# A change to a kernel

A Trainium2 kernel in raw Bass. Each change is traced through the code before it is run; then its result is given, and at the end why.

## The inputs

From the reference program:

~~~python
D_MODEL = 1024
BATCH = 1
SEQ = 512
DEPTH = 2
DEC_BATCH = 8
DEC_SEQ = 4
PAST_LEN = 1024
PAGE_SIZE = 128
M_HEADS = 4
M_HEAD_DIM = D_MODEL // 8
M_WIDTH = M_HEADS * M_HEAD_DIM
CONV_WIDTH = 4
M_CHUNK = 64
A_HEAD_DIM = 64
A_HEADS = (D_MODEL // 2) // A_HEAD_DIM
A_KV_HEADS = A_HEADS // 2
A_GROUP = A_HEADS // A_KV_HEADS
A_WIDTH = A_HEADS * A_HEAD_DIM
A_KV_WIDTH = A_KV_HEADS * A_HEAD_DIM
IDX_HEADS = 8
IDX_DIM = 64
TOPK_MAX = 256
Q_BLOCK = 128
ROPE_THETA = 10000.0
D_FF = ((8 * D_MODEL // 3 + 255) // 256) * 256
NORM_EPS = 1e-6
PROJ_SPLITS = (M_WIDTH, M_WIDTH, M_WIDTH, M_WIDTH, M_HEADS, M_HEADS,
               A_WIDTH, A_KV_WIDTH, A_KV_WIDTH, IDX_HEADS * IDX_DIM, IDX_DIM, IDX_HEADS)
D_IN = sum(PROJ_SPLITS)
MIX_WIDTH = M_WIDTH + A_WIDTH
kernel_name = "hybrid_mlstm_dsa_decoder_step"
_drawn_inputs = setup_inputs
def setup_inputs(seed: int = 0) -> dict:
    key = jax.random.key(seed)
    ks = jax.random.split(key, 24)
    n_pages = PAST_LEN // PAGE_SIZE
    n_used = DEC_BATCH * n_pages
    n_pool = n_used + n_used // 4
    def nrm(k, shape, scale=1.0):
        return scale * jax.random.normal(k, shape, jnp.float32)
    page_table = jax.random.permutation(ks[5], n_pool)[:n_used].reshape(DEC_BATCH, n_pages).astype(jnp.int32)
    b_gate = jnp.concatenate([nrm(ks[13], (DEPTH, M_HEADS), 0.1),
                              3.0 + nrm(ks[14], (DEPTH, M_HEADS), 0.5)], axis=-1)
    return {
        "x_prompt": nrm(ks[0], (BATCH, SEQ, D_MODEL)),
        "x_sample": nrm(ks[1], (DEC_BATCH, DEC_SEQ, D_MODEL)),
        "cache_k": nrm(ks[2], (DEPTH, n_pool, PAGE_SIZE, A_KV_HEADS, A_HEAD_DIM)),
        "cache_v": nrm(ks[3], (DEPTH, n_pool, PAGE_SIZE, A_KV_HEADS, A_HEAD_DIM)),
        "cache_kidx": nrm(ks[4], (DEPTH, n_pool, PAGE_SIZE, IDX_DIM)),
        "page_table": page_table,
        "state_C": nrm(ks[6], (DEPTH, DEC_BATCH, M_HEADS, M_HEAD_DIM, M_HEAD_DIM), 0.1),
        "state_n": nrm(ks[7], (DEPTH, DEC_BATCH, M_HEADS, M_HEAD_DIM), 0.1),
        "state_m": nrm(ks[8], (DEPTH, DEC_BATCH, M_HEADS)),
        "state_conv": nrm(ks[9], (DEPTH, DEC_BATCH, CONV_WIDTH - 1, 2 * M_WIDTH)),
        "g_mix": 1.0 + nrm(ks[10], (DEPTH, D_MODEL), 0.1),
        "w_in": nrm(ks[11], (DEPTH, D_MODEL, D_IN), D_MODEL ** -0.5),
        "conv_w": nrm(ks[12], (DEPTH, CONV_WIDTH, 2 * M_WIDTH), CONV_WIDTH ** -0.5),
        "b_gate": b_gate,
        "g_mout": 1.0 + nrm(ks[15], (DEPTH, M_WIDTH), 0.1),
        "g_q": 1.0 + nrm(ks[16], (DEPTH, A_HEAD_DIM), 0.1),
        "g_k": 1.0 + nrm(ks[17], (DEPTH, A_HEAD_DIM), 0.1),
        "w_out": nrm(ks[18], (DEPTH, MIX_WIDTH, D_MODEL), MIX_WIDTH ** -0.5),
        "g_ffn": 1.0 + nrm(ks[19], (DEPTH, D_MODEL), 0.1),
        "w_gate_up": nrm(ks[20], (DEPTH, D_MODEL, 2 * D_FF), D_MODEL ** -0.5),
        "w_down": nrm(ks[21], (DEPTH, D_FF, D_MODEL), D_FF ** -0.5),
    }
def setup_inputs(seed=0):
    import zlib
    import numpy as np
    out = dict(_drawn_inputs(seed))
    spreads = {}
    factors = {'g_q': 2.869}
    for name, (base, spread) in spreads.items():
        noise = np.random.default_rng([zlib.crc32(name.encode()), seed]).standard_normal(out[name].shape)
        drawn = base * np.exp(spread * noise) if base else spread * noise
        out[name] = __import__('jax').numpy.asarray(drawn.astype(out[name].dtype))
    for name, factor in factors.items():
        out[name] = (out[name] * factor).astype(out[name].dtype)
    return out
~~~

## The kernel

This version passes the check below. Parts that the changes do not touch are left out, as marked.

~~~python
from contextlib import ExitStack
import concourse.bass as bass
from concourse import mybir
F32 = mybir.dt.float32
F32R = mybir.dt.float32r
I32 = mybir.dt.int32
ACT = mybir.ActivationFunctionType
ALU = mybir.AluOpType
AX = mybir.AxisListType
P = 128
D = 1024
KT = D // P
SEQ = 512
DB, DT = 8, 4
NS = DB * DT
T = SEQ + NS
HALF = T // 2
DEPTH = 2
PAGE = 128
PAGES = 8
PAST = PAGE * PAGES
CONV_ROW = 568
POOL = DB * PAGES * 5 // 4
MH = 4
KVH, QH, IH, HD = 4, 8, 8, 64
DFF = 2816
FT = DFF // P
EPS = 1e-6
NEG = -1e30
# ... lines 30 to 36 stand in the diff
MQ, MK, MV, MO, MI, AQ, AK, IQ, IK = 0, 512, 1024, 1536, 2048, 2056, 2568, 3080, 3592
SLABS = ([("small", 0, 80)]
         + [("tok", c, 512) for c in (IQ, AQ, AK, MV, MO)]
         + [("conv", MQ, 512), ("conv", MK, 512)]
         + [("out", 0, 512), ("out", 512, 512)] + [("ffn", 256 * j, 256) for j in range(FT // 2)]
         + [("down", P * j, P) for j in range(KT)])
CONV0 = 1 + 5 * 5
OUT0 = CONV0 + 8
FFN0 = OUT0 + 8
DOWN0 = FFN0 + 2 * FT
SLOTS = {"small": 1, "tok": 5, "conv": 4, "out": 4, "ffn": 4, "down": 1}
CHUNK0 = 1
FEAT0 = CHUNK0 + 5 * KT
def slots_before(i):
    return sum(SLOTS[kind] for kind, _, _ in SLABS[:i])
STORES = 2 + DB + 1 + 2
# ... lines 53 to 59 left out
def build(nc, A, O):
    ctx = ExitStack()
    with ctx:
        def sb(name, cols, rows=P, dt=F32):
            return ctx.enter_context(nc.sbuf_tensor(name, [rows, cols], dt))
        layer_semaphores = []
        def sem(name, layer=True):
            s = ctx.enter_context(nc.semaphore(name))
            if layer:
                layer_semaphores.append(s)
# ... lines 70 to 78 left out
        s_vpage_in0 = sem("vpage_in0")
# ... lines 80 to 89 left out
        s_out_done = sem("out_done")
# ... lines 91 to 103 left out
        s_stored = sem("stored")
# ... lines 105 to 110 left out
        s_kt_turned = sem("kt_turned")
# ... lines 112 to 156 left out
        s_c_sum = sem("c_sum")
# ... lines 158 to 166 left out
        s_kt_copied = sem("kt_copied")
# ... lines 168 to 170 left out
        s_s_ptc = sem("s_ptc")
# ... lines 172 to 201 left out
        s_s_num = sem("s_num")
# ... lines 203 to 206 left out
        s_num = sem("num")
        s_s_turned = sem("s_turned")
# ... lines 209 to 212 left out
        s_a_turned = sem("a_turned")
# ... lines 214 to 239 left out
        pages = sb("pages", DB * PAGES, 1, I32)
        with ExitStack() as mixing:
            ring, proj, xn, cq, qk2, R4 = (mixing.enter_context(nc.sbuf_tensor(name, [P, cols], F32)) for name, cols in (
                ("ring", 2 * 4096),
                ("proj", 13860),
                ("xn", KT * T),
                ("cq", KT * T),
                ("qk2", KT * T),
                ("R4", 4224)))
        ring_low, h_high, x_high, x_low, w_split_even, w_split_odd = (ctx.enter_context(nc.sbuf_tensor(name, [P, cols], F32R)) for name, cols in (
# ... lines 250 to 259 left out
        sqv = cq[:, :].rearrange("p (k t) -> p k t", k=KT)
# ... lines 261 to 263 left out
        def conv_row(m):
            buf, at = conv_place(m)
            return buf[:, at:at + CONV_ROW]
        def conv_samples(m):
            buf, at = conv_place(m)
            return buf[:, at + 3 + SEQ:at + 571].rearrange("p (b c) -> p b c", b=DB)[:, :, 0:DT]
        g80 = proj[:, 0:400].rearrange("p (t c) -> p t c", t=5)
        qi = proj[:, 400:3600].rearrange("p (t h d) -> p t h d", t=5, h=10)
        qk = proj[:, 3600:7440].rearrange("p (t h d) -> p t h d", t=5, h=12)
        va = proj[:, 7440:8720].rearrange("p (t c) -> p t c", t=5)
        mv = proj[:, 8720:11300].rearrange("p (t h c) -> p t h c", t=5, h=MH)
        mo = proj[:, 11300:13860].rearrange("p (t c) -> p t c", t=5)
        hid = proj[:, 0:FT * T].rearrange("p (f t) -> p f t", f=FT)
        htok = proj[:, 400:2960].rearrange("p (t h d) -> p t h d", t=5, h=MH)
        kw = xn[:, 0:2560].rearrange("p (t h d) -> p t h d", t=5, h=MH)
# ... lines 279 to 285 stand in the diff
        gr = ([rawr[0:MH, T * r:T * r + T] for r in range(3)]
              + [proj[0:MH, 8720 + T * r:8720 + T * r + T] for r in range(4)])
        rm, ra = pen[0:MH, 0:T], pen[0:MH, T:2 * T]
        relu_p = R4[:, 0:1024].rearrange("p (s c) -> p s c", s=2)
        relu_s = R4[:, 0:2 * KEYS].rearrange("p (g c) -> p g c", g=2)
        ki_pages = R4[:, 2400:3424].rearrange("p (s g d) -> p s g d", s=2, g=PAGES)
        wx = R4[0:NS, 3500:3756]
        sd = [buf.rearrange("p (s t) -> p s t", s=4) for buf in (R4[:, 0:2048], ring[:, 4096:6144])]
        dtmp = R4[:, 2048:3072].rearrange("p (s t) -> p s t", s=2)
        ct = R4[:, 3072:4096].rearrange("p (s t) -> p s t", s=2)
        kmask = R4[0:NS, 3072:4096]
        wP = small[:, 0:32].rearrange("p (t h) -> p t h", t=4)
        wS = small[:, 32:96].rearrange("p (g c) -> p g c", g=2)
        qiTs = small[0:HD, 96:352].rearrange("p (b c) -> p b c", b=DB)
        kiTs = small[0:HD, 352:384]
# ... lines 301 to 320 left out
        s_pt = [buf.rearrange("p (g c) -> p g c", g=9) for buf in (proj[:, 11824:12976], rawr[:, 0:1152])]
        s_value = (ps(7)[:, 0:256], ps(0)[:, 0:256])
        s_logit = (psum[:, 0:KEYS], psum[:, 3 * 512 - NS:3 * 512 - NS + KEYS])
        small_ss = rawr[:, 1024:1084].rearrange("p (t h) -> p t h", t=5)
        m0T = tiny[0:MH, 0:8]
        bgate = tiny[0:MH, 8:10]
        mrow = tiny[0:MH, 46:55]
        winter = tiny[0:MH, 10:42]
        decT = tiny[0:8, 42:46]
        acol = gcols[:, 0:60].rearrange("p (t q h) -> p t q h", t=5, q=3)
        def logit_parts(g, turned):
            c = NS * g
            return ((s_logit[g][:, c:c + 512], turned[:, :, 0:512]), (s_logit[g][:, c + 512:c + PAST], turned[:, :, 512:PAST]),
                    (s_logit[g][:, PAST * (1 - g):PAST * (1 - g) + NS], kTnew))
        def halves_of(buf):
# ... lines 336 to 342 stand in the diff
        def v_pages(b):
            return V_PLACE[b].rearrange("p (g c) -> p g c", g=PAGES)
        k_in = (s_kpage_in0, s_kpage_in1, s_kpage_in2, s_kpage_in3, s_kpage_in4, s_kpage_in5, s_kpage_in6, s_kpage_in7)
        v_in = (s_vpage_in0, s_vpage_in1, s_vpage_in2, s_vpage_in3, s_vpage_in4, s_vpage_in5, s_vpage_in6, s_vpage_in7)
        def sig(f):
            return rawr[:, T * (f % 2):T * (f % 2) + T].rearrange("p (h t) -> p h t", h=2)
        def w_part(f, part):
            w = (w_split_even if f % 2 == 0 else w_split_odd)[:, 2048 * part:2048 * part + 2048]
            return w.rearrange("p (k u c) -> p k u c", k=KT, u=2)
        xh = x_high[:, :].rearrange("p (k t) -> p k t", k=KT)
        xl = x_low[:, :].rearrange("p (k t) -> p k t", k=KT)
        rstd_ffn = pen[:, 0:T]
        hh = h_high[:, 0:FT * T].rearrange("p (f t) -> p f t", f=FT)
        def hid_low(f):
            buf, c = (x_high, T * f) if f < 8 else (x_low, T * (f - 8)) if f < 16 else (w_split_odd, T * (f - 16))
            return buf[:, c:c + T]
        def down_part(c, part):
            at = 512 * (c % 8) + 256 * part
            return w_split_even[:, at:at + 256]
        CHUNKS = FT // 2
        def slab_view(i):
# ... lines 364 to 367 left out
            return ring[:, base:base + nk * cols].rearrange("p (k n) -> p k n", k=nk)
# ... lines 369 to 375 left out
        def chunk_high(s, k):
            at = (11300 if s < 4 else 400) + 512 * (k % 4)
            return h_high[:, at:at + 512]
        def feature_high(m):
            at = 400 + 1024 * (m % 3)
            return h_high[:, at:at + 1024].rearrange("p (k n) -> p k n", k=KT)
# ... lines 382 to 386 left out
        def sync_layer(block, l):
            @block.sync
            def _(sp):
                w_in, w_out, w_gu, w_down = (A[n][bass.ds(l, 1), :, :] for n in ("w_in", "w_out", "w_gate_up", "w_down"))
                lay = bass.ds(l, 1)
                sp.dma_start(vec[0:32, :], A["conv_w"][lay, :, :].rearrange("a j (m p) -> (a j m) p", p=P)).then_inc(s_vec_in, 16)
                sp.dma_start(vec[32:40, :], A["g_mix"][lay, :].rearrange("a (k p) -> (a k) p", p=P)).then_inc(s_vec_in, 16)
                sp.dma_start(vec[40:48, :], A["g_ffn"][lay, :].rearrange("a (k p) -> (a k) p", p=P)).then_inc(s_vec_in, 16)
                sp.dma_start(vec[48:80, :], A["state_n"][lay, :, :, :].rearrange("a b h d -> (a b h) d")).then_inc(s_vec_in, 16)
                sp.dma_start(R4[0:24, 3072:4096], A["state_conv"][lay, :, :, :].rearrange("a b j c -> (a b j) c")).then_inc(s_vec_in, 16)
                def load_slab(i):
# ... lines 398 to 400 left out
                    if i >= 2:
                        sp.wait_ge(s_out_done, slots_before(i - 1))
# ... lines 403 to 411 left out
                def page(i):
                    return bass.ds(l * POOL + sp.value_load(pages[0:1, i:i + 1], min_val=0, max_val=POOL - 1), 1)
                def load_index_keys(b):
                    for g in range(PAGES):
                        src = A["cache_kidx"][page(b * PAGES + g), :, :].rearrange("a p d -> p (a d)")
# ... lines 417 to 419 left out
                sp.dma_start(pen[0:MH, 0:2 * T], A["gate_rows"][:, :]).then_inc(s_gate_in, 16)
                sp.dma_start(m0T, A["state_m"][lay, :, :].rearrange("a b h -> h (a b)"), allow_slow_non_contiguous=True).then_inc(s_gate_in, 16)
                sp.dma_start(bgate[:, 0:1], A["b_gate"][lay, 0:MH].rearrange("a h -> h a"), allow_slow_non_contiguous=True).then_inc(s_gate_in, 16)
                sp.dma_start(bgate[:, 1:2], A["b_gate"][lay, MH:2 * MH].rearrange("a h -> h a"), allow_slow_non_contiguous=True).then_inc(s_gate_in, 16)
                sp.dma_start(gqk[:, 0:HD], A["g_q"][lay, :].partition_broadcast(P).rearrange("p a n -> p (a n)")).then_inc(s_gate_in, 16)
                sp.dma_start(gqk[:, HD:2 * HD], A["g_k"][lay, :].partition_broadcast(P).rearrange("p a n -> p (a n)")).then_inc(s_gate_in, 16)
                sp.dma_start(gmout[:, :], A["g_mout"][lay, :].partition_broadcast(P).rearrange("p a n -> p (a n)")).then_inc(s_gate_in, 16)
# ... lines 427 to 436 left out
                load_slab(4)
                load_slab(5)
                for b in range(2, DB):
                    sp.wait_ge(s_kiturn, 2 * b - 2)
                    load_index_keys(b)
                    if b == 4:
                        load_slab(6)
                load_slab(7)
                sp.wait_ge(s_out_free, 1 + 5 * 3)
                sp.dma_start(O["v_p"][lay, 0, :, :, :].rearrange("a (t p) h d -> p (a t) (h d)", p=P), va[:, 0:4, :]).then_inc(s_kv_stored, 16)
                sp.dma_start(O["v_s"][lay, :, :, :, :].rearrange("a b t h d -> (a b t) (h d)"), va[0:NS, 4, :]).then_inc(s_kv_stored, 16)
                sp.wait_ge(s_qk_ready, 1)
                sp.dma_start(O["k_p"][lay, 0, :, :, :].rearrange("a (t p) h d -> p (a t) (h d)", p=P), qk[:, 0:4, 8:12, :].rearrange("p t h d -> p t (h d)")).then_inc(s_kv_stored, 16)
                sp.dma_start(O["k_s"][lay, :, :, :, :].rearrange("a b t h d -> (a b t) (h d)"), qk[0:NS, 4, 8:12, :].rearrange("p h d -> p (h d)")).then_inc(s_kv_stored, 16)
# ... lines 451 to 474 stand in the diff
                sp.wait_ge(s_n_new, 1)
                sp.dma_start(O["n_s"][lay, :, :, :].rearrange("a b h d -> (a b) (h d)"), nrow).then_inc(s_stored, 16)
                sp.wait_ge(s_c_copied, 1)
                sp.dma_start(O["C_p"][lay, 0, :, :, :].rearrange("a h v d -> v (a h) d"), c_end.rearrange("p (h d) -> p h d", h=MH)).then_inc(s_stored, 16)
                sp.dma_start(O["n_p"][lay, 0, :, :].rearrange("a h d -> a (h d)"), n_end).then_inc(s_stored, 16)
# ... lines 480 to 502 stand in the diff
                load_slab(9)
                for i in range(10, len(SLABS)):
                    load_slab(i)
        def pool_layer(block, l):
            @block.gpsimd
            def _(pool):
                def cast_chunk(s, k):
                    if k == 0:
                        slab_arrived(pool, 1 + s)
                    if s == 4 and k == 0:
                        pool.wait_ge(s_idx_turned, 6)
                        pool.wait_ge(s_kidx_stored, 16 * 2)
                    if k >= 4:
                        pool.wait_ge(s_w_used, 7 * s + k - 3)
                    elif k == 3 and 1 <= s < 4:
                        pool.wait_ge(s_out_done, 1 + 5 * s)
# ... lines 519 to 521 left out
                def cast_feature(m):
# ... lines 523 to 526 left out
                    elif m == 1:
                        pool.wait_ge(s_out_done, CONV0)
                    elif m >= 3:
                        pool.wait_ge(s_out_done, CONV0 + m - 2)
# ... lines 531 to 541 left out
                def copy_tails(m):
                    pool.wait_ge(s_out_free, CONV0 + m + 1)
# ... lines 544 to 564 left out
                for m in range(8):
                    low_feature(m)
                    if m == 2:
                        pool.wait_ge(s_out_free, CONV0)
# ... lines 569 to 578 left out
                    pool.tensor_tensor(kmask.rearrange("p (b d) -> p b d", b=DB), kw[0:NS, 4, h, :].unsqueeze(1).broadcast_to([NS, DB, P]),
                                       const("blk", NS).unsqueeze(2).broadcast_to([NS, DB, P]), ALU.mult).then_inc(s_kmask_ready, 1)
                pool.wait_ge(s_ktok_copied, 5)
                pool.wait_ge(s_cq_done, 8)
                mask_keys(0)
                pool.wait_ge(s_dec_copied, 1)
                for h in range(MH):
                    pool.tensor_tensor(c0[:, :, h, :], c0[:, :, h, :], dec_bc[:, DB * h:DB * h + DB].unsqueeze(2).broadcast_to([P, DB, P]), ALU.mult)\
                        .then_inc(s_c_decayed, 1)
                for n in range(4 * MH):
                    s = n % 4
                    pool.wait_ge(s_sd, n + 1)
                    blk = sd[n // 4 % 2][:, s, P * s:P * s + P]
                    pool.affine_select(out=blk, in_=blk, compare_op=ALU.is_ge, fill=0.0, base=0,
                                       pattern=[[1, P]], channel_multiplier=-1).then_inc(s_sd_masked, 1)
# ... lines 594 to 599 stand in the diff
                chain = [0]
                def step(ins):
                    chain[0] += 1
                    ins.then_inc(s_act_chain, 1)
                    act.wait_ge(s_act_chain, chain[0])
                def norm(squares, summed, rstd_ready, out):
                    for k in range(KT):
                        if squares is s_sq2:
                            act.wait_ge(s_out_free, OUT0 + k + 1)
                        act.activation(sqv[:, k, :], xv[:, k, :], ACT.Square).then_inc(squares, 1)
                    act.wait_ge(summed, 1)
                    step(act.activation(out, ps(4, 2).rearrange("p (h t) -> p h t", h=2)[:, :, 0:HALF], ACT.Ln,
                                        bias=eps[:, :], scale=1.0 / D))
                    act.activation(out, out, ACT.Exp, scale=-0.5).then_inc(rstd_ready, 1)
                def slot(n):
                    act.wait_ge(s_out_done, n + 1)
                    return ps(2 * (n % 2), 2)
                def token_tile(s, t, parts, func=ACT.Copy):
                    r = TILES[t][1]
                    act.wait_ge(s_out_done, 1 + 5 * s + t + 1)
# ... lines 620 to 630 left out
                def conv_silu(m):
                    act.wait_ge(s_conv_z, m + 1)
                    row, new = conv_row(m), conv_samples(m)
                    act.activation(row[:, 0:SEQ], row[:, 0:SEQ], ACT.Silu)
                    act.activation(row[:, SEQ:T].rearrange("p (b t) -> p b t", b=DB), new, ACT.Silu).then_inc(s_conv_silu, 1)
                def read_conv(m):
                    src = slot(CONV0 + m).rearrange("p (h t) -> p h t", h=2)
# ... lines 638 to 767 left out
                def head_squares(h, rows, tiles):
                    if rows == P and h >= 2:
                        act.wait_ge(s_head_squared, h - 1)
                    for t in tiles:
                        at = P * (4 * (h % 2) + t if rows == P else 8 + h)
                        ins = act.activation(rawr[0:rows, at:at + P], htok[0:rows, t, h, :], ACT.Square, accum_out=hss[0:rows, t, h:h + 1])
# ... lines 774 to 794 left out
                act.wait_ge(s_c_sum, 1)
                act.activation(c_end, ps(2), ACT.Copy)
                act.activation(n_end, ps(3)[0:1, :], ACT.Copy).then_inc(s_c_copied, 1)
                act.wait_ge(s_c_new, MH)
                act.wait_ge(s_stored, 16 * STORES)
                for h in range(MH):
                    act.wait_ge(s_mix_turned, h + 1)
                    act.activation(mixv[:, h, :], ps(2 * (h % 2), 2)[:, 0:T], ACT.Copy).then_inc(s_mix_copied, 1)
                def copy_keys(b):
                    for i in range(4):
                        act.wait_ge(s_kt_turned, 4 * b + i + 1)
                        if b >= 2 and i == 0:
                            act.wait_ge(s_s_log, b - 1)
                        act.activation(kTb[b % 2][:, i // 2, 512 * (i % 2):512 * (i % 2) + 512], ps(5 + i % 2), ACT.Copy).then_inc(s_kt_copied, 1)
                def sample_probs(g):
                    act.wait_ge(s_s_neg, g + 1)
                    act.activation(s_prob, s_logit[g], ACT.Exp, bias=s_stat[:, g:g + 1], scale=HD ** -0.5,
                                   accum_out=s_stat[:, 2 + g:3 + g]).then_inc(s_s_exp, 1)
# ... lines 813 to 823 stand in the diff
                    act.wait_ge(s_out_done, FFN0 + 2 * f + 1)
                    if f >= 2:
                        act.wait_ge(s_up_free, f - 1)
                    act.activation(sig(f), ps(0, 2).rearrange("p (h t) -> p h t", h=2)[:, :, 0:HALF], ACT.Silu).then_inc(s_gate_silu, 1)
                act.wait_ge(s_up_free, FT)
                for f in range(FT):
                    act.activation(hid_low(f), hid[:, f, :], ACT.Copy).then_inc(s_high_copied, 1)
                act.wait_ge(s_low_ready, FT)
                act.wait_ge(s_out_done, DOWN0 + 1)
                for f in range(FT):
                    act.activation(hh[:, f, :], hid[:, f, :], ACT.Copy).then_inc(s_hid_split, 1)
        def tensor_layer(block, l):
            @block.tensor
            def _(pe):
                def slot(n):
# ... lines 839 to 845 left out
                def token_chunk(s, k, tiles=range(5)):
                    high, low = chunk_high(s, k), slab_low(1 + s)[:, k, :]
                    pe.wait_ge(s_w_low, chunk_unit(s, k) + 1)
                    for t in tiles:
# ... lines 850 to 854 left out
                        for q, (v, w) in enumerate(((xh, high), (xl, high), (xh, low))):
                            mm = pe.matmul(ps(t)[0:r, :], v[:, k, c:c + r], w, start=(k == 0 and q == 0), stop=(k == KT - 1 and q == 2))
                        if k == KT - 1:
                            mm.then_inc(s_out_done, 1)
                        elif t == 4:
                            mm.then_inc(s_w_used, 1)
                def conv_tile(m, between=None):
                    n = CONV0 + m
# ... lines 863 to 866 left out
                    for k in range(KT):
                        for q, (w, v) in enumerate(((high, xh), (high, xl), (low, xh))):
# ... lines 869 to 871 left out
                        if k == KT - 1:
                            mm.then_inc(s_out_done, 1)
                        if between is not None:
                            between(k)
                def feature_tile(i, n, c, src):
# ... lines 877 to 884 left out
                    mm.then_inc(s_out_done, 1)
                def down_tile(m):
                    out = slot(DOWN0 + m)
                    for k in range(FT):
# ... lines 889 to 894 left out
                        for q, (w, v) in enumerate(((0, hh[:, k, :]), (0, hid_low(k)), (1, hh[:, k, :]))):
# ... lines 896 to 898 left out
                        if k == FT - 1:
                            mm.then_inc(s_out_done, 1)
                        elif k % 2 == 1:
                            mm.then_inc(s_down_used, 1)
                def split_tile(f, u):
                    n = FFN0 + 2 * f + u
                    out = slot(n)
                    for k in range(KT):
# ... lines 907 to 910 left out
                        for q, (w, v) in enumerate(((0, xh), (0, xl), (1, xh))):
# ... lines 912 to 915 left out
                    mm.then_inc(s_out_done, 1)
# ... lines 917 to 932 left out
                for t, (c, r) in enumerate(TILES):
                    for k in range(KT):
                        if t == 0:
                            pe.wait_ge(s_xn_ready, k + 1)
                        for q, (v, w) in enumerate(((xh, small_high), (xl, small_high), (xh, slab_low(0)))):
                            mm = pe.matmul(out[0:r, 80 * t:80 * t + 80], v[:, k, c:c + r], w[:, k, :],
                                           start=(k == 0 and q == 0), stop=(k == KT - 1 and q == 2))
                mm.then_inc(s_out_done, 1)
# ... lines 941 to 945 left out
                for q in range(2):
                    for t, (c, r) in enumerate(TILES):
# ... lines 948 to 955 left out
                for t, (c, r) in enumerate(TILES):
                    for q, row in enumerate((0, 4, 5)):
                        pe.transpose(ps(7)[0:r, 12 * t + MH * q:12 * t + MH * q + MH], gr[row][:, c:c + r], ident[0:MH, 0:MH])
# ... lines 959 to 997 left out
                def turn_index_keys(b, hf):
                    if hf == 0:
                        pe.wait_ge(s_kipage_in0 if b % 2 == 0 else s_kipage_in1, 16 * PAGES * (b // 2 + 1))
# ... lines 1001 to 1033 left out
                def turn_pair(g):
                    if g == 0:
                        pe.wait_ge(s_out_free, CONV0)
# ... lines 1037 to 1084 left out
                pe.wait_ge(s_out_free, OUT0)
# ... lines 1086 to 1102 left out
                for g in range(9):
                    if g < 8:
# ... lines 1105 to 1107 left out
                        for i in range(4):
                            mm = pe.transpose(ps(g % 2)[:, P * i:P * i + P], c0[:, b0 + i, h, :], ident)
# ... lines 1110 to 1161 left out
                for h in range(MH):
# ... lines 1163 to 1174 left out
                    mm.then_inc(s_num, 1)
# ... lines 1176 to 1181 left out
                mm.then_inc(s_c_sum, 1)
# ... lines 1183 to 1188 left out
                mm.then_inc(s_s_turned, 1)
                def turn_out(j):
# ... lines 1191 to 1193 left out
                        mm = pe.transpose(ps(4 + j % 2)[:, P * f:P * f + P], qk[:, j, 2 * f:2 * f + 2, :].rearrange("p h d -> p (h d)"), ident)
                    mm.then_inc(s_a_turned, 1)
                turn_out(0)
                turn_out(1)
                pe.wait_ge(s_c_copied, 1)
                for h in range(MH):
                    pe.wait_ge(s_hn_ready, h + 1)
                    if h >= 2:
                        pe.wait_ge(s_mix_copied, h - 1)
                    for t, (c, r) in enumerate(TILES):
                        mm = pe.transpose(ps(2 * (h % 2), 2)[:, c:c + r], htok[0:r, t, h, :], ident[0:r, 0:r])
                    mm.then_inc(s_mix_turned, 1)
                turn_out(2)
                turn_out(3)
                pe.wait_ge(s_mix_copied, MH)
# ... lines 1209 to 1216 stand in the diff
                        for q in range(4):
                            pg = 4 * (i % 2) + q
                            mm = pe.transpose(ps(5 + i % 2)[:, P * q:P * q + P], k_pages(b)[:, pg, P * (i // 2):P * (i // 2) + P], ident)
                        mm.then_inc(s_kt_turned, 1)
                def sample_logits(b):
                    pe.wait_ge(s_kt_copied, 4 * b + 4)
                    g, r0 = b // 4, NS * (b % 4)
                    for dst, keys in logit_parts(g, kTb[b % 2])[0:2]:
                        for p in range(2):
                            mm = pe.matmul(dst[r0:r0 + NS, :], s_q[:, p, b, :], keys[:, p, :], start=(p == 0), stop=False,
                                           skip_group_check=True)
                    mm.then_inc(s_s_log, 1)
                def finish_logits(g):
                    new = logit_parts(g, kTb[0])[2][0]
                    for b in range(4 * g, 4 * g + 4):
                        for p in range(2):
                            pe.matmul(new[NS * (b % 4):NS * (b % 4) + NS, :], s_q[:, p, b, :], kTnew[:, p, :], start=(p == 0), stop=False,
                                      skip_group_check=True)
                    pe.wait_ge(s_sample_mask, 1)
                    for (dst, _), (c, w) in zip(logit_parts(g, kTb[0]), ((0, 512), (512, 512), (PAST, NS))):
                        mm = pe.matmul(dst, const("rep", NS)[:, P * g:P * g + P], pen_s[:, c:c + w], start=False, stop=True,
                                       skip_group_check=True)
# ... lines 1239 to 1245 stand in the diff
                    pe.transpose(ps(2)[0:NS, P:2 * P], s_prob[:, new:new + NS], ident).then_inc(s_s_pt, 1)
                def sample_values(b):
                    g, r0 = b // 4, NS * (b % 4)
                    pe.wait_ge(s_s_ptc, g + 1)
                    pe.wait_ge(v_in[b], 16 * PAGES)
                    out = s_value[g][r0:r0 + NS, :]
                    for pg in range(PAGES):
                        pe.matmul(out, s_pt[g][:, pg, r0:r0 + NS], v_pages(b)[:, pg, :], start=(pg == 0), stop=False)
# ... lines 1254 to 1270 stand in the diff
                        turn_probs(1)
                    sample_values(b)
                for g in range(2):
                    pe.wait_ge(s_s_rows_ready, g + 1)
                    for p in range(2):
                        mm = pe.transpose(ps(1)[:, P * (2 * g + p):P * (2 * g + p) + P], s_rows[g][:, P * p:P * p + P], ident)
                mm.then_inc(s_s_rows_turned, 1)
                pe.wait_ge(s_mix_ready, 1)
                for m in range(8):
                    feature_tile(8 + m // 4, OUT0 + m, P * (m % 4), mixv)
                    if m >= 2:
                        sum_squares(s_sq2, m - 2)
                sum_squares(s_sq2, KT - 2)
                sum_squares(s_sq2, KT - 1).then_inc(s_sum2, 1)
# ... lines 1285 to 1291 left out
        def vector_layer(block, l):
            @block.vector
            def _(dve):
# ... lines 1295 to 1299 left out
                def spread(ap, shape, at):
                    return ap.unsqueeze(at).broadcast_to(shape)
# ... lines 1302 to 1323 left out
                def rope(buf, h0, nh, tmp):
                    for tiles, r in ((slice(0, 4), P), (slice(4, 5), NS)):
                        nt = 4 if r == P else 1
                        a = buf[0:r, tiles, h0:h0 + nh, 0:32]
                        b = buf[0:r, tiles, h0:h0 + nh, 32:64]
# ... lines 1329 to 1354 left out
                def seqs(row):
                    return row[:, SEQ:T].rearrange("p (b t) -> p b t", b=DB)
# ... lines 1357 to 1376 left out
                def norm_heads(h0, h1, part, out):
# ... lines 1378 to 1380 left out
                    for t, (_, r) in enumerate(TILES):
# ... lines 1382 to 1388 left out
                    for t, (_, r) in enumerate(TILES):
# ... lines 1390 to 1432 left out
                def taps(m, js):
                    row, r_ = conv_row(m), raw[m]
                    if js[0] == 0:
                        dve.wait_ge(s_out_free, CONV0 + m + 1)
                    for j in js:
                        w = vT[:, 8 * j + m:8 * j + m + 1]
                        if j == 0:
                            ins = dve.tensor_scalar(row, r_[:, j:j + CONV_ROW], w, None, ALU.mult)
                        else:
                            ins = dve.scalar_tensor_tensor(out=row, in0=r_[:, j:j + CONV_ROW], scalar=w, in1=row, op0=ALU.mult, op1=ALU.add)
# ... lines 1443 to 1480 left out
                for t, (_, r) in enumerate(TILES):
                    dve.wait_ge(s_ktok_turned, t + 1)
                    if t == 0:
                        dve.wait_ge(s_out_done, OUT0)
                    dve.tensor_tensor(kw[0:r, t, :, :], ps(2 + t % 2)[0:r, :].rearrange("p (h d) -> p h d", h=MH),
                                      columns(t, r, 2).unsqueeze(2).broadcast_to([r, MH, P]), ALU.mult).then_inc(s_ktok_copied, 1)
                for _ in range(PICKS_TURN):
# ... lines 1488 to 1517 left out
                def add_memories(h):
                    dve.wait_ge(s_c_decayed, h + 1)
                    dve.wait_ge(s_u_sum, h + 1)
                    dve.tensor_tensor(c0[:, :, h, :], c0[:, :, h, :], ps(6, 2).rearrange("p (b d) -> p b d", b=DB), ALU.add).then_inc(s_c_new, 1)
# ... lines 1522 to 1528 left out
                def values(h):
                    dve.wait_ge(s_num, h + 1)
# ... lines 1531 to 1538 left out
                for n in range(4 * MH):
# ... lines 1540 to 1544 left out
                    if s == 0 and h >= 2:
                        dve.wait_ge(s_num, h - 1)
                    dve.scalar_tensor_tensor(out=sd[h % 2][:, s, P * s:SEQ], in0=dtmp[:, n % 2, P * s:SEQ], scalar=P ** -0.5,
                                             in1=ps(2 + n % 2)[:, 0:SEQ - P * s], op0=ALU.mult, op1=ALU.mult).then_inc(s_sd, 1)
                    if n in PICKS_MEM:
# ... lines 1550 to 1563 left out
                dve.wait_ge(s_s_turned, 1)
# ... lines 1565 to 1579 left out
                dve.wait_ge(s_stored, 16 * STORES)
                for j in range(4):
                    dve.wait_ge(s_a_turned, j + 1)
                    dve.tensor_copy(mixv[:, 4:8, P * j:P * j + P], ps(4 + j % 2).rearrange("p (f t) -> p f t", f=4)).then_inc(s_a_copied, 1)
                for _ in range(TOPK_S // 8 - PICKS_CONV - PICKS_TURN - len(PICKS_MEM)):
# ... lines 1585 to 1601 left out
                def halves(n):
                    dve.wait_ge(s_out_done, n + 1)
# ... lines 1604 to 1615 left out
                for m in range(KT):
                    v = xv[:, m, :].rearrange("p (h t) -> p h t", h=2)
                    dve.tensor_tensor(v, v, halves(OUT0 + m), ALU.add).then_inc(s_out_free, 1)
                split_weights(0)
                dve.wait_ge(s_out_free, OUT0 + KT)
# ... lines 1621 to 1631 left out
                def split_down(c):
# ... lines 1633 to 1635 left out
                    if c >= 8:
                        m, k = (c - 8) // CHUNKS, (c - 8) % CHUNKS
                        if k == CHUNKS - 1:
                            dve.wait_ge(s_out_done, DOWN0 + m + 2)
# ... lines 1640 to 1658 left out
        with nc.Block() as block:
            @block.sync
            def _(sp):
                sp.dma_start(con[:, :], A["consts"][:, :]).then_inc(s_x_in, 16)
                sp.dma_start(xtok[:, 0:4, :], A["x_prompt"][0, :, :].rearrange("(t p) d -> p t d", p=P)).then_inc(s_x_in, 16)
                sp.dma_start(xtok[0:NS, 4, :], A["x_sample"][:, :, :].rearrange("b t d -> (b t) d")).then_inc(s_x_in, 16)
                sp.dma_start(pages[:, :], A["page_table"][:, :].rearrange("(a b) g -> a (b g)", a=1)).then_inc(s_x_in, 16)
            @block.tensor
            def _(pe):
                pe.wait_ge(s_x_in, 64)
                for k in range(KT):
                    if k >= 4:
                        pe.wait_ge(s_x_copied, k - 3)
                    for t, (c, r) in enumerate(TILES):
                        mm = pe.transpose(ps(2 * (k % 4), 2)[:, c:c + r], xtok[0:r, t, P * k:P * k + P], ident[0:r, 0:r])
                    mm.then_inc(s_x_turned, 1)
            @block.vector
            def _(dve):
                dve.memset(eps[:, :], EPS)
                for k in range(KT):
                    dve.wait_ge(s_x_turned, k + 1)
                    dve.tensor_copy(xv[:, k, :], ps(2 * (k % 4), 2)[:, 0:T]).then_inc(s_x_copied, 1)
                dve.wait_ge(s_x_copied, KT)
        with nc.Fori(0, DEPTH) as l:
            with nc.Block() as layer:
                sync_layer(layer, l)
                pool_layer(layer, l)
                act_layer(layer, l)
                tensor_layer(layer, l)
                vector_layer(layer, l)
            nc.all_engine_barrier()
            clearers = (nc.sync, nc.scalar, nc.vector, nc.tensor, nc.gpsimd)
            for i, s in enumerate(layer_semaphores):
                clearers[i % len(clearers)].sem_clear(s)
            nc.all_engine_barrier()
        with nc.Block() as block:
            @block.tensor
            def _(pe):
                for t, (c, r) in enumerate(TILES):
                    if t >= 4:
                        pe.wait_ge(s_x_copied, KT + t - 3)
                    for k in range(KT):
                        mm = pe.transpose(ps(2 * (t % 4), 2)[0:r, P * k:P * k + P], xv[:, k, c:c + r], ident)
                    mm.then_inc(s_x_turned, 1)
            @block.vector
            def _(dve):
                for t, (c, r) in enumerate(TILES):
                    dve.wait_ge(s_x_turned, KT + t + 1)
                    dve.tensor_copy(xtok[0:r, t, :], ps(2 * (t % 4), 2)[0:r, :]).then_inc(s_x_copied, 1)
            @block.sync
            def _(sp):
                for t, (c, r) in enumerate(TILES):
# ... lines 1711 to 1719 left out
_INS = ["x_prompt", "x_sample", "cache_k", "cache_v", "cache_kidx", "page_table", "state_C", "state_n", "state_m", "state_conv",
        "g_mix", "w_in", "conv_w", "b_gate", "g_mout", "g_q", "g_k", "w_out", "g_ffn", "w_gate_up", "w_down"]
def _constants():
# ... lines 1723 to 1736 left out
    row = np.arange(NS)
    same = row[:, None] // DT == row[None, :] // DT
    put("bcm", (same & (row[:, None] <= row[None, :])).astype(np.float32))
    put("newpen", np.where(same & (row[None, :] <= row[:, None]), 0.0, NEG))
    put("blk", (row[:, None] // DT == np.arange(DB)[None, :]).astype(np.float32))
    wide = np.arange(2 * P)
    put("rep", ((wide[None, :] // NS == row[:, None] // DT) & (wide[None, :] % DT == row[:, None] % DT)).astype(np.float32))
# ... lines 1744 to 1750 left out
def kernel(**inputs):
# ... lines 1752 to 1756 left out
    for n in ("cache_k", "cache_v"):
        data[n] = data[n].reshape(DEPTH * POOL, PAGE, KVH * HD)
    data["cache_kidx"] = data["cache_kidx"].reshape(DEPTH * POOL, PAGE, HD)
    data["consts"], data["gate_rows"] = _constants()
    arrays, A, O = {}, {}, {}
    for n, a in data.items():
        arrays[f"in_{n}_dram"] = a
        A[n] = nc.dram_tensor(f"in_{n}_dram", a.shape, mybir.dt.from_np(a.dtype), kind="ExternalInput").ap()
    for n, shape in _OUTS:
        O[n] = nc.dram_tensor(f"out_{n}_dram", shape, F32, kind="ExternalOutput").ap()
    build(nc, A, O)
    r = run_bass_kernel_spmd(nc, [arrays], core_ids=[0])
    return tuple(r.results[0][f"out_{n}_dram"] for n, _ in _OUTS)
~~~

## The check

Each version is built for the chip and then run in the instruction-level simulator with its race detector on. The run must end, and the outputs must be finite and agree with the reference within bounds. A version can fail by a data race, a semaphore race, a deadlock, NaN or inf, wrong values, a read of memory that it has not written, or a refusal by the build. The simulator fills memory that was never written with NaN and refuses most reads of bytes that still belong to an earlier tile.

## Change 1, to the kernel above

~~~diff
--- before.py
+++ after.py
@@ -30,7 +30,7 @@
 GONE = -3e38
 KEYS = PAST + NS
 TOPK_P, TOPK_S = 128, 256
-PICKS_CONV, PICKS_TURN, PICKS_MEM = 12, 6, range(1, 16, 2)
+PICKS_CONV, PICKS_TURN, PICKS_MEM = 12, 2, range(3, 16, 4)
 AP_STEPS = 6
 AP_LAG = 3
 TILES = [(0, P), (P, P), (2 * P, P), (3 * P, P), (SEQ, NS)]
@@ -279,7 +279,7 @@
         raw = [rawr[:, 576 * (m % 3):576 * (m % 3) + 576] for m in range(8)]
         qiT = qk2[:, 0:2048].rearrange("p (g t) -> p g t", g=4)
         kiTb = qk2[0:HD, 2048:4096].rearrange("p (s c) -> p s c", s=2)
-        c0 = cq[:, 0:4096].rearrange("p (b h d) -> p b h d", b=DB, h=MH)
+        c0 = ring[:, 0:4096].rearrange("p (b h d) -> p b h d", b=DB, h=MH)
         qT = qk2[:, 0:2048].rearrange("p (g t) -> p g t", g=4)
         kT2 = x[:, 0:1024].rearrange("p (g t) -> p g t", g=2)
         penv = pen[:, :].rearrange("p (j s) -> p j s", j=3)
@@ -336,7 +336,7 @@
             return [buf[:, c:c + 2048] for c in (0, 2048)]
         (first0, first1), (cq0, cq1), (qk0, qk1) = (halves_of(buf) for buf in (ring[:, 0:4096], cq, qk2))
         spare0, spare1 = proj[:, 5392:7440], proj[:, 3344:5392]
-        K_PLACE = (first0, first1, cq0, cq1, spare0, qk0, cq0, first0)
+        K_PLACE = (cq0, cq1, first0, first1, spare0, qk0, cq0, first0)
         V_PLACE = halves_of(ring[:, 4096:8192]) + halves_of(R4) + [spare1, qk1, cq1, spare0]
         def k_pages(b):
             return K_PLACE[b].rearrange("p (g c) -> p g c", g=PAGES)
@@ -451,24 +451,22 @@
                 sp.wait_ge(s_gate_rows_ready, 1)
                 sp.dma_start(O["m_p"][lay, 0, :].rearrange("a h -> h a"), mrow[:, 0:1], allow_slow_non_contiguous=True).then_inc(s_kv_stored, 16)
                 sp.dma_start(O["m_s"][lay, :, :].rearrange("a b h -> h (a b)"), mrow[:, 1:9], allow_slow_non_contiguous=True).then_inc(s_kv_stored, 16)
-                sp.wait_ge(s_out_done, OUT0)
+                sp.wait_ge(s_out_done, CONV0 + 4)
                 for b in range(DB):
                     sp.dma_start(c0[:, b, :, :], A["state_C"][lay, b, :, :, :].rearrange("a h v d -> v (a h) d")).then_inc(s_c0_in, 16)
+                sp.wait_ge(s_out_done, OUT0)
                 sp.dma_start(nrow, A["state_n"][lay, :, :, :].rearrange("a b h d -> (a b) (h d)")).then_inc(s_c0_in, 16)
-                def load_pages(b, names):
+                def load_keys(b):
                     for g in range(PAGES):
-                        at = page(b * PAGES + g)
-                        for name in names:
-                            buf, sem = (k_pages(b), k_in[b]) if name == "cache_k" else (v_pages(b), v_in[b])
-                            sp.dma_start(buf[:, g, :], A[name][at, :, :].rearrange("a p d -> p (a d)")).then_inc(sem, 16)
-                def load_both(b):
-                    load_pages(b, ("cache_k", "cache_v"))
+                        sp.dma_start(k_pages(b)[:, g, :], A["cache_k"][page(b * PAGES + g), :, :].rearrange("a p d -> p (a d)")).then_inc(k_in[b], 16)
+                load_keys(0)
+                load_keys(1)
+                for g in range(PAGES):
+                    sp.dma_start(v_pages(1)[:, g, :], A["cache_v"][page(PAGES + g), :, :].rearrange("a p d -> p (a d)")).then_inc(v_in[1], 16)
+                load_keys(5)
                 sp.wait_ge(s_tail_copied, 1)
                 sp.dma_start(O["conv_p"][lay, 0, :, :].rearrange("a j c -> (a j) c"), tail_rows[0:3, :]).then_inc(s_stored, 16)
                 sp.dma_start(O["conv_s"][lay, :, :, :].rearrange("a b j c -> (a b j) c"), tail_rows[3:27, :]).then_inc(s_stored, 16)
-                load_pages(0, ("cache_k",))
-                load_pages(1, ("cache_k", "cache_v"))
-                load_pages(5, ("cache_k",))
                 sp.wait_ge(s_c_new, MH)
                 for b in range(DB):
                     sp.dma_start(O["C_s"][lay, b, :, :, :].rearrange("a h v d -> v (a h) d"), c0[:, b, :, :]).then_inc(s_stored, 16)
@@ -480,23 +478,16 @@
                 sp.wait_ge(s_stored, 16 * STORES)
                 sp.wait_ge(s_kv_stored, 16 * 6)
                 sp.wait_ge(s_kidx_stored, 16 * 2)
-                load_pages(2, ("cache_k",))
-                load_pages(3, ("cache_k",))
+                load_keys(2)
+                load_keys(3)
                 sp.wait_ge(s_a_turned, 4)
-                load_pages(4, ("cache_k",))
-                load_pages(0, ("cache_v",))
-                load_pages(2, ("cache_v",))
-                load_pages(3, ("cache_v",))
-                load_pages(4, ("cache_v",))
-                load_pages(5, ("cache_v",))
+                load_keys(4)
                 sp.wait_ge(s_kt_turned, 4)
-                load_pages(7, ("cache_k",))
-                sp.wait_ge(s_kt_turned, 4 * 4)
-                load_both(6)
+                load_keys(6)
+                sp.wait_ge(s_kt_turned, 4 * 3)
+                load_keys(7)
                 sp.wait_ge(s_x_spilled, 16)
                 sp.dma_start(x[:, :], x_spill).then_inc(s_x_back, 16)
-                sp.wait_ge(s_kt_turned, 4 * 5)
-                load_pages(7, ("cache_v",))
                 sp.wait_ge(s_kt_turned, 4 * DB)
                 load_slab(8)
                 sp.wait_ge(s_s_pv, 2)
@@ -594,6 +585,24 @@
                     if s == 3 and n < 4 * MH - 1:
                         pool.wait_ge(s_u_sum, n // 4 + 1)
                         mask_keys(n // 4 + 1)
+                def load_values(b):
+                    for g in range(PAGES):
+                        row = pool.value_load(pages[0:1, b * PAGES + g:b * PAGES + g + 1], min_val=0, max_val=POOL - 1)
+                        pool.dma_start(v_pages(b)[:, g, :], A["cache_v"][bass.ds(l * POOL + row, 1), :, :].rearrange("a p d -> p (a d)")).then_inc(v_in[b], 16)
+                pool.wait_ge(s_num, MH)
+                load_values(0)
+                pool.wait_ge(s_c_sum, 1)
+                load_values(5)
+                pool.wait_ge(s_stored, 16 * STORES)
+                load_values(2)
+                load_values(3)
+                pool.wait_ge(s_a_turned, 4)
+                pool.wait_ge(s_s_turned, 1)
+                load_values(4)
+                pool.wait_ge(s_kt_turned, 4 * 2)
+                load_values(6)
+                pool.wait_ge(s_kt_turned, 4 * 5)
+                load_values(7)
         def act_layer(block, l):
             @block.scalar
             def _(act):
@@ -813,11 +822,15 @@
                     act.wait_ge(s_s_pt, g + 1)
                     act.activation(s_pt[g][:, 0:8, :].rearrange("p g c -> p (g c)"), ps(5, 2), ACT.Copy)
                     act.activation(s_pt[g][0:NS, 8, :], ps(2)[0:NS, P:2 * P], ACT.Copy).then_inc(s_s_ptc, 1)
-                for b in range(6):
-                    copy_keys(b)
-                sample_probs(0)
+                copy_keys(0)
+                copy_keys(1)
+                copy_keys(2)
+                copy_keys(3)
+                copy_keys(4)
+                copy_keys(5)
                 copy_keys(6)
                 copy_keys(7)
+                sample_probs(0)
                 sample_probs(1)
                 norm(s_sq2, s_sum2, s_rstd2, rstd_ffn.rearrange("p (h t) -> p h t", h=2))
                 for f in range(FT):
@@ -1209,8 +1222,6 @@
                 pe.wait_ge(s_s_q_ready, 1)
                 def turn_keys(b):
                     pe.wait_ge(k_in[b], 16 * PAGES)
-                    if b == 6:
-                        pe.wait_ge(s_s_ptc, 1)
                     for i in range(4):
                         if 4 * b + i >= 2:
                             pe.wait_ge(s_kt_copied, 4 * b + i - 1)
@@ -1239,7 +1250,7 @@
                     mm.then_inc(s_s_logits, 1)
                 def turn_probs(g):
                     pe.wait_ge(s_s_exp, g + 1)
-                    pe.wait_ge(s_kt_copied, 24 if g == 0 else 32)
+                    pe.wait_ge(s_kt_copied, 4 * DB)
                     for i in range(8):
                         pe.transpose(ps(5, 2)[:, P * i:P * i + P], s_prob[:, NS * g + P * i:NS * g + P * i + P], ident)
                     new = PAST * (1 - g)
@@ -1254,17 +1265,15 @@
                     pe.matmul(out, s_pt[g][0:NS, 8, r0:r0 + NS], va[0:NS, 4, :], start=False, stop=True).then_inc(s_s_pv, 1)
                 pe.wait_ge(s_a_copied, 4)
                 turn_keys(0)
-                for b in range(5):
-                    turn_keys(b + 1)
+                for b in range(DB):
+                    if b + 1 < DB:
+                        turn_keys(b + 1)
+                    if b == DB - 1:
+                        turn_probs(0)
                     sample_logits(b)
-                    if b == 3:
+                    if b == 5:
                         finish_logits(0)
-                turn_probs(0)
-                sample_logits(5)
-                turn_keys(6)
-                turn_keys(7)
-                sample_logits(6)
-                sample_logits(7)
+                pe.wait_ge(s_s_ptc, 1)
                 finish_logits(1)
                 for b in range(DB):
                     if b == 4:
~~~

### Trace

1. The diff, hunk by hunk.
 - PICKS constants: conv 12, turn 6→2, mem 8 picks→`range(3, 16, 4)` (4 picks). Vector queue only.
 - `c0` moves from `cq[:, 0:4096]` to `ring[:, 0:4096]`.
 - `K_PLACE`: pages 0 and 1 move to cq0, cq1; pages 2 and 3 to first0, first1. Entries 4 to 7 stay: spare0, qk0, cq0, first0.
 - Sync: state_C loads wait on `s_out_done >= CONV0 + 4`. Key loads come ahead of the tail stores. All value loads but page 1 leave this queue.
 - Pool: value loads on its own queue, after the mask loop.
 - Scalar: `sample_probs(0)` moves after `copy_keys(7)`.
 - Tensor: `turn_keys(6)` loses its `s_s_ptc` wait; `turn_probs` waits for 32 copies; the order of logits and probabilities changes; `s_s_ptc >= 1` precedes `finish_logits(1)`.

2. Picks. The tail loop runs `TOPK_S // 8 - PICKS_CONV - PICKS_TURN - len(PICKS_MEM)`. Before: 32-12-6-8 = 6. After: 32-12-2-4 = 14. The total stays 32, all in one queue, so the count closes.

3. `c0` in the ring's low half. The ring has 8192 columns, and slab i uses one half; the base line is left out, but `load_slab` waits `slots_before(i - 1)` for i >= 2, so slab i reuses slab i-2's half. Even slabs take the low half. Slab 6 is ("conv", MQ), slab 7 ("conv", MK), slab 8 the first "out". The convs are 4 slots each from CONV0 = 26. Slab 6's slots are 26..29, so `s_out_done >= CONV0 + 4` = 30 says slab 6 is consumed by tensor matmuls. Does another engine still read the low half? Pool casts the features and the low parts before the matmul uses them, so they precede the increments. `slab_low` lies elsewhere (`ring_low`). `load_slab(8)` itself waits on the same number, 30, and comes after 4·DB key turns. The new wait equals the ring's own rule, so this closes.

4. Old occupants of cq: `sqv` (squares) and, before this change, `c0`. Page 0's key load now writes cq0 and page 1's writes cq1 after only `s_out_done >= OUT0` = 34. Previously state_C was loaded into the same `cq[:, 0:4096]` after the same `s_out_done >= OUT0`. The new DMA comes after that wait, so cq gets no earlier writer than before. cq0 and cq1 cover columns 0:4096, the same bytes. Does the load of page 5 into qk0 come too early? It formerly sat after `s_tail_copied`, on a queue that had waited for OUT0. Now it precedes `sp.wait_ge(s_tail_copied, 1)`. qk0 is `qk2[:, 0:2048]`, which holds `qiT` and later `qT` under the same name.

5. `qT = qk2[:, 0:2048]` holds the prompt's attention queries. When is it last read? The reads are in tensor lines left out, after `turn_pair`, which begins with `s_out_free >= CONV0`. A tensor matmul using `qT` would precede the conv tiles or run `between` them: `conv_tile(m, between=None)` calls `between(k)`. If prompt attention runs between conv tiles, OUT0 covers it, as `s_out_done` 34 is the last conv tile's last matmul; a `between(k)` for k = KT-1 would follow that increment. The `s_tail_copied` increment sits in left-out lines; it depends on `copy_tails(m)`, which waits `s_out_free >= CONV0 + m + 1`, so its latest is `s_out_free >= 34`, the eighth conv read. That is a later moment than OUT0 by an evacuation. Nothing printed shows a `qT` reader after OUT0; the unseen lines decide, and the verdict does not rest on them.

6. Page 1 values: `v_pages(1)` is `ring[:, 6144:8192]`, slab 7's half. Slab 7's slots are 30..33, so OUT0 = 34 covers it. The half also holds `sd[1] = ring[:, 4096:6144]`, which is page 0's value place, disjoint from page 1's. This closes.

7. Page 0 values on Pool: `v_pages(0)` = `ring[:, 4096:6144]` = `sd[1]`. `pool.wait_ge(s_num, MH)` = 4, after all heads' matmuls. `sd[1]` is read by heads 1 and 3; `values(h)` reads PSUM. The same reuse is guarded on Vector by `s_num >= h - 1`, so `s_num` marks the end of sd reads for that head. But `s_c_sum` follows `s_num` in the tensor queue; it reads keys and values for c_end, not sd, judging by the name. Closed as far as printed.

8. Page 5 values: V_PLACE[5] = qk1 = `qk2[:, 2048:4096]`, after `s_c_sum >= 1`. Formerly after the stores of 16·STORES and `s_a_turned`. What lives in qk1? Before: `kiTb` (64 rows), and conv rows whose placement is unseen (`conv_place`, and `xn`, `cq`, `qk2` widths are all KT·T = 4352). The mLSTM's transposed q and k sit in the conv rows, whose tensor uses end by `s_c_sum`; sample memory reads (`s_s_num`) also precede it in the printed declaration order. Tensor matmuls complete in order by the Trainium skill's TensorE page, so `s_c_sum` follows all earlier tensor reads. Turning at `s_s_turned` uses small rows.

9. Pages 2 and 3 values in R4 halves 0:2048 and 2048:4096, after `s_stored >= 16*STORES`; 13 stores × 16 = 208. R4 holds `sd[0]`, `dtmp`, `ct`, `kmask`, tail rows perhaps; formerly the same wait preceded, plus `s_a_turned >= 4`. `s_stored` includes c_s, C_p and n_p stores, hence `s_c_copied`, after `s_c_sum`. `dtmp` is read by Vector into sd before `s_num`. `relu` buffers in R4 belong to index work, earlier. This closes.

10. Page 4 values: spare1 = `proj[:, 3344:5392]`, inside `qi`/`qk` space. `qk` starts at 3600 with 768 columns per tile: tiles 0 to 2 lie in 3600..5904. `turn_out(j)` reads `qk[:, j, ...]`, closed by `s_a_turned >= 4`. Sample tile 4 at 6672 is outside. `htok` ends at 2960. `s_s_turned` covers the rest.

11. Page 6 values: cq1, after `s_kt_turned >= 8`. cq1 holds page 1's keys now; 8 turns finish pages 0 and 1. Page 7 values: spare0, holding page 4's keys; `4 * 5` = 20 turns finish page 4. Page 6 keys: cq0, holding page 0's keys, wait 4. Page 7 keys: first0, holding page 2's keys, wait 12. All agree. Pages 2 and 3 keys go in the ring's low half, where `c0` was stored: `s_stored >= 208` covers C_s stores, since each DMA gives 16 and all 13 are awaited. `c0` other readers: tensor's transposes of `c0` precede Pool's decays (`s_c_decayed`) through Pool's wait on `s_dec_copied`, unchanged; x restoring sits after `s_x_spilled`.

12. Semaphore sharing: `v_in[b]` is per page, incremented by one queue each; 8 × 16 = 128. Pool DMAs are SWDGE and may increment 16. The page registers: `pool.value_load(pages...)` reads SBUF loaded under `s_x_in`, awaited in the first block by tensor alone; sync formerly read it itself in a later block after the block's end and the tensor's wait. The same end of block precedes Pool. `l * POOL + row` is built as a dynamic slice on Pool, whose engine has the loop too.

13. Deadlock in the sample stage. Tensor: turn_keys(0), then b=0: turn_keys(1), logits(0); ... b=5: turn_keys(6), logits(5), finish(0); b=6: turn_keys(7), logits(6); b=7: `turn_probs(0)`, logits(7). turn_probs(0) needs `s_s_exp >= 1`, needing `s_s_neg`, from `s_s_logits` 1 at finish(0), already past. `s_kt_copied >= 32` comes from copy_keys(7). copy_keys(7) needs `s_s_log >= 6`, i.e. logits(5), past. Scalar then runs sample_probs(0): exp, then waits `s_s_pt >= 1` from turn_probs(0). Then `s_s_ptc`. No cycle.

14. PSUM overlap. `s_logit[0]` = columns 0:1056, banks 0 to 2; `s_logit[1]` = 1504:2560, banks 2 (last 32) to 4. In bank 2, group 0 uses 1024:1056 and group 1's new-key part 1504:1536. turn_probs(0) writes bank 2 columns 128:256 with a transpose, which the PSUM page says clears bank bits across its quadrants (32 output rows: quadrant 0).

15. Group 1's new part in bank 2 is started in `finish_logits(1)`, after `s_s_ptc >= 1`, so nothing of it is open when the transpose writes. Groups 1's main parts: `c = 32`, `s_logit[1][:, 32:544]` = 1536:2048, bank 3, and bank 4. Logits(4) to (6) run there while Scalar reads group 0 in banks 0 to 2: different banks. finish(0) touches bank 2 columns 1024:1056. Scalar's `s_prob` copy of bank 2 is closed by `s_s_ptc` before finish(1) writes bank 2.

16. Banks 5 and 6: turn_probs(0) after 32 copies, all keys turned, so no key transpose follows. turn_probs(1) needs `s_s_exp >= 2`, which Scalar runs after its own group 0 copy. `kTb[b % 2]` rewrite awaits `s_s_log >= b - 1`. logits(7) after turn_probs(0) reads kTb[1], with no later writer. `s_prob` rewrite in sample_probs(1) follows the `s_s_pt >= 1` wait. `s_pt[0]` = `proj[:, 11824:12976]`, in `mo`, and `s_pt[1]` in rawr are unchanged.

17. Pool progress and sync: `load_slab(8)` after 32 turns writes the ring's low half, where first0/first1 keys 2, 3, 7 were turned. `load_slab(9)` waits `s_s_pv` in printed lines before the high half. Pool's later cast work in the layer (features) appears before the loop; it issues nothing after load_values(7).

18. Forecast. The riskiest new accesses are page 5's keys into qk0 ahead of the tail wait, resting on `sp.wait_ge(s_out_done, OUT0)`, and page 5's values into qk1 on `s_c_sum`. No printed reader of either follows its wait, and every counted wait matches the moved place. The residue is the unseen readers of `qT` and of the conv rows. A pass is the likelier result.

Verdict before the run: it passes the check (chance of passing: 66 in 100).

### Result

The version failed with a semaphore race.

~~~text
SemaphoreRace: Pool (I-12610) drains, which waits for semaphore $108 vpage_in0 to reach 256, the software DGE's count for the DMAs it queued on it, but the semaphore is at 128 after being decremented or cleared without a dma_reset: on hardware Pool is still waiting (dma_reset the semaphore before clearing it).
~~~

## Trying a fix

The message says that Pool's drain waits for 256 on `vpage_in0`, which stands at 128. `load_values(0)` queues 8 DMAs of 16, so 128 per layer; the software DGE's count runs on to 256 over both layers of `nc.Fori(0, DEPTH)`, while `sem_clear(s)` after the first layer zeroes only the semaphore. The change's `pool.dma_start(...).then_inc(v_in[b], 16)` set this off; Sync queued these loads before. `v_in[2]` to `v_in[7]` have the same slip; `v_in[1]` is still Sync's. The repair that the message names is to reset Pool's count before the clear. As `clearers` rotates over five engines, a reset on Pool would not be ordered before another engine's clear, so Pool does both for these seven, between the two barriers. Returning the loads to Sync would undo the change.

~~~diff
--- before.py
+++ after.py
@@ -1699,5 +1699,9 @@
             clearers = (nc.sync, nc.scalar, nc.vector, nc.tensor, nc.gpsimd)
             for i, s in enumerate(layer_semaphores):
-                clearers[i % len(clearers)].sem_clear(s)
+                if any(s is v for v in v_in[:1] + v_in[2:]):
+                    nc.gpsimd.dma_reset(range(s.num, s.num + 1))
+                    nc.gpsimd.sem_clear(s)
+                else:
+                    clearers[i % len(clearers)].sem_clear(s)
             nc.all_engine_barrier()
         with nc.Block() as block:
~~~

After the reset the second layer's software count restarts at zero, so its drain asks for 128, which the eight DMAs supply. The first barrier puts both operations after the layer's waits, and the second before new increments. All seven Pool-fed semaphores are covered. The risks are that `dma_reset` takes a range of semaphore numbers, built here from the handle's number, and a second fault behind this one. The drain was reached in the second layer with its 128 arrived, which favours the rest. Chance of passing: 74 in 100.

The patched version passed the check.

The run confirms that a reset and a clear on Pool for these seven semaphores satisfy the check; the patched version was not run on a chip. This cures the fault and keeps the value loads on Pool, giving up only the spread of these clears over the engines. "a reset on Pool would not be ordered before another engine's clear" is too wide: ahead of the first barrier it would be. That placement was not run. The declarations of `s_vpage_in2` to `s_vpage_in7` are left out, and the message names `vpage_in0` alone, so that the other six had the same fault is inferred from their `then_inc(v_in[b], 16)`, not shown.

## Why change 1 failed

The rule comes from the message: if a semaphore on which Pool's software DGE counts DMAs is cleared and then used again for Pool's DMAs, the clear alone does not reset that count; the cure that the message names is a `dma_reset` before the clear. `sem("vpage_in0")` keeps `layer=True`, which puts it among the cleared ones. Before the change Sync issued these loads, so Pool kept no count that a clear could contradict. That a chip would hang rests on the message alone.

The trace in hindsight. Step 12 went wrong. It recounted `v_in[b]` as "8 × 16 = 128" and noted "Pool DMAs are SWDGE and may increment 16", but stopped at one layer. It never held the printed `nc.Fori(0, DEPTH)`, `sem(name, layer=True)` and the `sem_clear` loop against this semaphore. Those lines show that it is filled and cleared once per layer; that the clear alone leaves Pool's count, and that a reset before it cures this, is known from the message. The patched version adds that reset and leaves the loads and their waits alone.

Step 8's remark that `s_s_num` precedes `s_c_sum` in the declaration order is false: `s_c_sum` is declared first, and declaration order fixes no order of execution. Step 15 is loose in saying that logits(4) to (6) run while Scalar reads group 0: `finish_logits(0)` follows `sample_logits(5)`, so of these only logits(6) can overlap that read.

To carry over. When a DMA moves to Pool's queue from another, follow its completion semaphore past the wait, through the loop's end where there is a loop: if it is cleared and then used again for Pool's DMAs, look for a `dma_reset` ordered before the clear.
